# A change to a kernel

A Trainium2 kernel in raw Bass. Each change is traced through the code before it is run; then its result is given, and at the end why.

## The inputs

From the reference program:

~~~python
D_MODEL = 1024
BATCH = 1
SEQ = 512
DEPTH = 1
ROPE_THETA = 500000.0
NORM_EPS = 1e-6
BLOCK_Q = 128
MLA_HEADS = 8
MLA_NOPE_DIM = 64
MLA_ROPE_DIM = 32
MLA_QK_DIM = MLA_NOPE_DIM + MLA_ROPE_DIM
MLA_V_DIM = 64
MLA_Q_RANK = 384
MLA_KV_RANK = 256
MLA_WIDTH = MLA_HEADS * MLA_V_DIM
DIFF_HEADS = 4
DIFF_HEAD_DIM = 64
DIFF_V_DIM = 2 * DIFF_HEAD_DIM
DIFF_ROT_DIM = DIFF_HEAD_DIM // 4
DIFF_QK_WIDTH = DIFF_HEADS * 2 * DIFF_HEAD_DIM
DIFF_WIDTH = DIFF_HEADS * DIFF_V_DIM
N_BRANCHES = 2
IN_SIZES = (MLA_Q_RANK, MLA_KV_RANK, MLA_ROPE_DIM, DIFF_QK_WIDTH, DIFF_QK_WIDTH, DIFF_WIDTH, N_BRANCHES * D_MODEL)
IN_WIDTH = MLA_Q_RANK + MLA_KV_RANK + MLA_ROPE_DIM + 2 * DIFF_QK_WIDTH + DIFF_WIDTH + N_BRANCHES * D_MODEL
FFN_HIDDEN = ((-(-8 * D_MODEL // 3) + 255) // 256) * 256
CHUNK = 64
EPS = 1e-6
ATT_HEADS = 16
ATT_KV_HEADS = 2
HEAD_DIM = 64
ATT_GROUP = ATT_HEADS // ATT_KV_HEADS
ATT_WIDTH = ATT_HEADS * HEAD_DIM
KV_WIDTH = ATT_KV_HEADS * HEAD_DIM
def setup_inputs(seed=0):
    out = dict(first_inputs(seed))
    for name, value in second_inputs(seed + 1).items():
        if name != "x":
            out[name + "_2"] = value
    return out
def setup_inputs(seed=0):
    import zlib
    import numpy as np
    out = dict(_drawn_inputs(seed))
    spreads = {}
    factors = {'norm_mix_g': 3.063,
     'b_gate': 3.195,
     'mla_q_norm_g': 8.0,
     'mla_kv_norm_g': 8.0,
     'diff_lambda_k1': 8.0,
     'diff_lambda_q2': 8.0,
     'diff_subln_g': 6.647,
     'norm_ffn_g': 3.972,
     'norm_final_g': 2.842,
     'norm_g_2': 3.021,
     'b_merge_2': 24.562,
     'att_sinks_2': 64.0,
     'sg_b_2': 2.905,
     'sg_ln_g_2': 8.0,
     'sg_ln_b_2': 29.666}
    for name, (base, spread) in spreads.items():
        noise = np.random.default_rng([zlib.crc32(name.encode()), seed]).standard_normal(out[name].shape)
        drawn = base * np.exp(spread * noise) if base else spread * noise
        out[name] = __import__('jax').numpy.asarray(drawn.astype(out[name].dtype))
    for name, factor in factors.items():
        out[name] = (out[name] * factor).astype(out[name].dtype)
    return out
~~~

## The kernel

This version passes the check below. Parts that the changes do not touch are left out, as marked.

~~~python
import math
from contextlib import ExitStack
import concourse.bass as bass
from concourse import mybir
ALU = mybir.AluOpType
ACT = mybir.ActivationFunctionType
AX = mybir.AxisListType
F32 = mybir.dt.float32
F32R = mybir.dt.float32r
I32 = mybir.dt.int32
P = 128
S = 512
TT = S // P
# ... lines 14 to 19 left out
MQ = MN + MR
QR, KVR = 384, 256
LAT = QR + KVR + MR
DH, DD, DV = 4, 64, 128
# ... lines 24 to 29 left out
        ("norm_ffn_g", 8), ("norm_g_2", 8), ("b_merge_2", 16)]
ROW0 = {}
# ... lines 32 to 39 stand in the diff
_u = 0
for _n, _c in COUNTS:
    U0[_n] = _u
# ... lines 43 to 46 left out
def group_of(u):
    d = U0["down"]
    if u < d:
        return u
    if u < d + 12:
        return d + (u - d) // 3
# ... lines 53 to 83 stand in the diff
    return 2 * (g - sum(a < g for a in ACT_FREED)) + m + 1
def scaled_when(t, n, by_dve, by_act):
    d, a = 3 * (n - 1), 2 * (n - 1)
    return (((by_dve, d + 1),), ((by_act, a + 1),), ((by_dve, d + 2),), ((by_dve, d + 3), (by_act, a + 2)))[t]
def freed(u, m):
    return dve_freed(group_of(u), m)
def build(nc, A):
    with ExitStack() as ctx:
        def sem(name):
            return ctx.enter_context(nc.semaphore(name))
        def sems(names):
            return [sem(n) for n in names.split()]
        def keep(name, shape, dt=F32):
            return ctx.enter_context(nc.sbuf_tensor(name, shape, dt))
        def overlay(*tensors):
            with ExitStack() as sub:
                return [sub.enter_context(nc.sbuf_tensor(n, s, d)) for n, s, d in tensors]
# ... lines 101 to 114 left out
        tmp = keep("tmp", [P, 2, S])
        (rope_m, rope_d, pt) = overlay(("rope_m", [P, 2, S], F32), ("rope_d", [P, 2, S], F32), ("pt", [P, 2, S], F32))
        (p2, o_sb, o_sq) = overlay(("p2", [P, 2, S], F32), ("o_sb", [P, S], F32), ("o_sq", [P, S], F32))
        res = keep("res", [P, TT, D])
        (x_in, x_sc, rows, lamv, pos_i, pos_i2, pos_f, rt) = overlay(
            ("x_in", [P, TT, D], F32), ("x_sc", [P, TT, D], F32), ("rows", [P, P], F32), ("lamv", [P, 4, DD], F32),
            ("pos_i", [P, S], I32), ("pos_i2", [P, S], I32), ("pos_f", [P, 2, S], F32), ("rt", [P, 4, S], F32))
# ... lines 122 to 128 stand in the diff
            om_hi = b1keep("om_hi", [P, 4, S], F32R)
            om_lo = b1keep("om_lo", [P, 4, S], F32R)
            prob = b1keep("prob", [P, 4, S])
            with ExitStack() as sub:
                qm, km, vm = [sub.enter_context(nc.sbuf_tensor(n, s, F32)) for n, s in (
                    ("qm", [P, MH, S]), ("km", [P, MH, S]), ("vm", [P, TT, MH * MV]))]
            with ExitStack() as sub:
# ... lines 136 to 142 stand in the diff
                                         ("sl", [P, 2, S], F32), ("gf_b", [P, D], F32))
        (n_sc,) = overlay(("n_sc", [P, TT, D], F32))
        with ExitStack() as b2:
            def b2keep(name, shape, dt=F32):
                return b2.enter_context(nc.sbuf_tensor(name, shape, dt))
            def b2share(*tensors):
                with ExitStack() as sub:
                    return [sub.enter_context(nc.sbuf_tensor(n, s, d)) for n, s, d in tensors]
# ... lines 151 to 188 left out
        w_hi_made, w_lo_made, w_used = sems("w_hi_made w_lo_made w_used")
        first_bank_full, bank_free, bank_free_act = sems("first_bank_full bank_free bank_free_act")
        x_landed = [sem(f"x_landed{t}") for t in range(TT)]
        (rows_landed, pos_landed, lam_landed, freq_landed, sink_landed, res_landed, gf_landed, wg_landed,
         sgb_landed, ln_landed, fg_landed, out_written) = sems(
            "rows_landed pos_landed lam_landed freq_landed sink_landed res_landed gf_landed wg_landed "
            "sgb_landed ln_landed fg_landed out_written")
        (ident_made, consts_made, iota_made, cols_turned, cols_made) = sems(
            "ident_made consts_made iota_made cols_turned cols_made")
        dve_chain, act_chain, pool_chain = sems("dve_chain act_chain pool_chain")
        (norm_squared, rstd_made, norm_scaled, norm_scaled_act, norm_turned, norm_hi, norm_lo) = sems(
            "norm_squared rstd_made norm_scaled norm_scaled_act norm_turned norm_hi norm_lo")
        angle_ready, sincos_made, lam_summed, lam_exp = sems("angle_ready sincos_made lam_summed lam_exp")
# ... lines 202 to 207 stand in the diff
         diff_rinv_made) = sems(
            "diff_s_full diff_max_made diff_exp_made diff_p_ready diff_t_full diff_pt_made diff_pv_done "
            "diff_rinv_made")
        (o_copied, o_squared, diff_rstd_made, o_scaled, o_turned, od_hi_made, od_made) = sems(
            "o_copied o_squared diff_rstd_made o_scaled o_turned od_hi_made od_made")
        merged, merged_hi, merged_lo, h_hi_made, h_lo_made = sems("merged merged_hi merged_lo h_hi_made h_lo_made")
        x_gained, down_squared, x3_made = sems("x_gained down_squared x3_made")
        (q2_roped, q2_hi_made, q2_lo_made, k_roped, k_hi_made, k_lo_made, v_turned, v2_made, wg_turned, wg_made) = sems(
            "q2_roped q2_hi_made q2_lo_made k_roped k_hi_made k_lo_made v_turned v2_made wg_turned wg_made")
        (win_s_full, win_max_made, win_exp_made, win_t_full, win_pt_made, win_pv_done, z_tanh, sink_diff,
         sink_exp, a_kept, a_turned, a_gated, at_hi_made, at_lo_made) = sems(
            "win_s_full win_max_made win_exp_made win_t_full win_pt_made win_pv_done z_tanh sink_diff sink_exp "
            "a_kept a_turned a_gated at_hi_made at_lo_made")
        (gelu_made, vs_summed, vs_squared, vs_normed, mix_full, mix_gated, sg_hi_made, sg_lo_made) = sems(
            "gelu_made vs_summed vs_squared vs_normed mix_full mix_gated sg_hi_made sg_lo_made")
        (y_sum, y_hi_made, y_lo_made, fin_squared, fin_made, fin_made_act) = sems(
# ... lines 224 to 270 left out
        def _(sp):
            def load(u, s, src, k, w):
                dst = slot(stage, s, k, w)
                if len(src.shape) == 4:
                    dst = dst.rearrange("p k (h e) -> p k h e", h=src.shape[2])
# ... lines 276 to 279 left out
            def straight(u):
                if u >= 2:
                    sp.wait_ge(w_lo_made, u - 1)
                load(u, u % 2, *unit_source(u))
# ... lines 284 to 324 left out
            for u in range(U0["q2"], NU):
# ... lines 326 to 339 left out
                straight(u)
# ... lines 341 to 343 left out
                    sp.wait_ge(done, count)
                sp.dma_start(ov[:, t, :], res[:, t, :]).then_inc(out_written, 16)
            sp.wait_ge(out_written, 16 * TT)
        def landed_count(u):
            def dmas(v):
                return 3 if U0["qn"] <= v < U0["kn"] else 2 if U0["kn"] <= v < U0["gate_b"] else 1
            return 16 * sum(dmas(v) for v in range(u % 2, u + 1, 2))
        @block.gpsimd
        def _(pool):
            pool.memset(ident[:, :], 1.0).then_inc(pool_chain, 1)
            pool.memset(tmp[:, 0, 0:P], 0.0).then_inc(pool_chain, 1)
            pool.memset(tmp[:, 1, :], 0.0).then_inc(pool_chain, 1)
            pool.memset(halfpi, math.pi / 2).then_inc(pool_chain, 1)
            pool.iota(pos_i2[:, :], pattern=[[1, S]], base=0, channel_multiplier=0).then_inc(iota_made, 1)
# ... lines 358 to 368 left out
            G = nc.gpsimd
            linked = [4]
            def linked_after(ins):
# ... lines 372 to 377 stand in the diff
                linked_after(G.tensor_scalar(v, diff_ssq, 1.0 / DV, EPS, ALU.mult, ALU.add))
                if hd:
                    pool.wait_ge(o_scaled, TT * hd)
                linked_after(G.tensor_scalar(y.bitcast(I32), v.bitcast(I32), -0.5, float(0x5f3759df),
                                             ALU.mult, ALU.add))
                for step in range(3):
# ... lines 384 to 388 left out
                    else:
                        G.tensor_tensor(y, y, t, ALU.mult).then_inc(diff_rstd_made, 1)
                        pool.wait_ge(diff_rstd_made, hd + 1)
        @block.scalar
        def _(act):
            def hi(u):
# ... lines 395 to 399 left out
                nc.scalar.activation(w_hi[:, s, 0:k * w], stage[:, s, 0:k * w], ACT.Copy).then_inc(w_hi_made, 1)
            def bank(u, m):
                g = group_of(u)
                if m == 0:
                    act.wait_ge(first_bank_full, g + 1)
                else:
                    act.wait_ge(w_used, u + 1)
                return ps_mm[:, 2 * (g % 2) + m, :]
# ... lines 408 to 419 left out
            def norm_hi_chunk(row, base, k):
                act.wait_ge(norm_turned, base + k + 1)
                nc.scalar.activation(act_hi[:, k, :], side_bank(k), ACT.Copy,
                                     scale=col[:, ROW0[row] + k:ROW0[row] + k + 1]).then_inc(norm_hi, 1)
            def norm_hi_chunks(row, base):
# ... lines 425 to 432 stand in the diff
                                         ).then_inc(signal, 1)
            def half_scale(m, made, out, src, signal):
                act.wait_ge(rstd_made, made)
                t, n = ((1, D), (3, D // 2))[m]
                nc.scalar.activation(out[:, t, 0:n], src[:, t, 0:n], ACT.Copy, scale=rstd[:, t:t + 1]
# ... lines 438 to 458 left out
            for n, tab in enumerate((rope_m, rope_d, rope2)):
                act.wait_ge(angle_ready, n + 1)
                nc.scalar.activation(tab[:, 1, :], rt[:, 2, :], ACT.Sin).then_inc(act_chain, 1)
                nc.scalar.activation(tab[:, 0, :], rt[:, 3, :], ACT.Sin, scale=-1.0, bias=halfpi
                                     ).then_inc(sincos_made, 1)
# ... lines 464 to 466 left out
            act.wait_ge(bank_free, freed(2, 1))
# ... lines 468 to 483 left out
            for m in range(2):
                gate_bank(5, m, 4 + m)
            hi(7)
            for m in range(2):
                gate_bank(6, m, 6 + m)
            def spread_q(h):
                if h % 4 == 0:
# ... lines 491 to 497 stand in the diff
                    dst, i, scale = (qm, v - U0["qn"], MQ ** -0.5) if v < U0["qp"] else (km, v - U0["kn"], 1.0)
                    for m in range(2):
                        nc.scalar.activation(dst[0:MN, 4 * i + 2 * m + 1, :], bank(v, m)[MN:P, :],
                                             ACT.Copy, scale=scale).then_inc(nope_kept, 1)
                if v == U0["kn"] + 1 or v == U0["mv"]:
                    for h in range(2 * (v - U0["kn"]) - 2, 2 * (v - U0["kn"])):
                        spread_q(h)
            NP = 4 * MH
            for p in range(MLA_STEPS + 1):
                if p > LAG and (p - LAG - 1) % 4 == 3:
                    h = (p - LAG - 1) // 4
                    rr = slice((h % 2) * MV, (h % 2) * MV + MV)
                    act.wait_ge(pv_done, p - LAG)
                    nc.scalar.activation(om_hi[rr, h // 2, :], ps_o[rr, :], ACT.Copy).then_inc(o_hi_made, 1)
                if LAG <= p < NP + LAG:
# ... lines 513 to 517 left out
                    nc.scalar.activation(pt[:, q % 2, 0:n], ps_t[:, 0:n], ACT.Copy).then_inc(pt_made, 1)
# ... lines 519 to 526 left out
                                         bias=nmax[:, p % 4:p % 4 + 1],
                                         accum_out=rsum[:, p % 4:p % 4 + 1]).then_inc(exp_made, 1)
# ... lines 529 to 540 stand in the diff
                hd, r = (p - LAG - 4) // 4, (p - LAG - 4) % 4
                if 0 <= hd < DH and r == 0:
# ... lines 543 to 546 left out
                    for t in range(TT):
                        c = 4 * (hd % 2) + t
                        nc.scalar.activation(o_sb[:, t * P:(t + 1) * P], ps_o[:, t * P:(t + 1) * P], ACT.Copy,
                                             scale=diff_rinv[:, c:c + 1]).then_inc(o_copied, 1)
                if 0 <= hd < DH and r == 3:
                    act.wait_ge(o_turned, hd + 1)
                    nc.scalar.activation(od_hi[:, hd, :], ps_t[:, :], ACT.Copy,
                                         scale=col[:, ROW0["diff_subln_g"]:ROW0["diff_subln_g"] + 1]
                                         ).then_inc(od_hi_made, 1)
                if LAG <= p < NP + LAG:
# ... lines 557 to 561 left out
                    nc.scalar.activation(pt[:, q % 2, 0:n], ps_t[:, 0:n], ACT.Copy).then_inc(diff_pt_made, 1)
# ... lines 563 to 573 left out
                                             accum_out=diff_sum[:, c:c + 1]).then_inc(diff_exp_made, 1)
                if 0 <= hd < DH and r == 0:
# ... lines 576 to 581 stand in the diff
                if c % 2 and c < 7:
                    hi(U0["mrg_d"] + (c + 1) // 2 + 1)
                if c >= 0:
                    act.wait_ge(merged, c + 1)
                    nc.scalar.activation(act_hi[:, c, :], gates[:, c, :], ACT.Copy, scale=0.5).then_inc(merged_hi, 1)
            def hi_at(u, s, count, k, w):
                act.wait_ge(w_landed[s], count)
                act.wait_ge(w_used, u - 1)
                nc.scalar.activation(w_hi[:, s, 0:k * w], stage[:, s, 0:k * w], ACT.Copy).then_inc(w_hi_made, 1)
            uf = U0["ffn"]
            lc = {uf % 2: landed_count(uf - 2) + 16, (uf + 1) % 2: landed_count(uf - 1) + 16}
            for i in range(4):
# ... lines 594 to 598 left out
                for m in range(2):
                    act.wait_ge(bank_free, freed(u, m))
# ... lines 601 to 605 left out
            with act.Fori(0, KF // 2) as j:
                s0, s1 = uf % 2, (uf + 1) % 2
                hi_at(j * 2 + (uf + 1), s1, j * 16 + lc[s1], 8, 256)
                for m in range(2):
# ... lines 610 to 614 left out
                    nc.scalar.activation(sl[:, m, :], ps_mm[:, 2 * (uf % 2) + m, :], ACT.Silu
                                         ).then_inc(bank_free_act, 1)
# ... lines 617 to 661 left out
            def z_bank(u, m):
                if u > U0["zs"]:
                    act.wait_ge(bank_free, freed(u - 1, m))
                nc.scalar.activation(tmp[:, m, :], bank(u, m), ACT.Tanh, scale=0.5
                                     ).then_inc(z_tanh, 1)
# ... lines 667 to 671 left out
            for i in range(4):
                u = U0["za"] + i
                hi(u + 1)
                for m in range(2):
                    nc.scalar.activation(gz[:, 2 * i + m, :], bank(u, m), ACT.Silu).then_inc(bank_free_act, 1)
            NP = WIN_PIECES
            for p in range(WIN_STEPS + 1):
                if LAG <= p < NP + LAG:
# ... lines 680 to 683 left out
                    if q // 8:
                        nc.scalar.activation(pt2[:, q % 2, :], ps_t[:, :], ACT.Copy).then_inc(win_pt_made, 1)
# ... lines 686 to 699 left out
                                             bias=nm2[:, j:j + 1], accum_out=rs2[:, j:j + 1]
                                             ).then_inc(win_exp_made, 1)
# ... lines 702 to 709 stand in the diff
            for i in range(4):
                u = U0["u2"] + i
                hi(u + 1)
                for m in range(2):
                    c = 2 * i + m
                    act.wait_ge(bank_free, freed(u - 1, m))
# ... lines 716 to 718 left out
                for c in (2 * i, 2 * i + 1):
                    nc.scalar.activation(at_hi[:, c, :], gz[:, c, :], ACT.Copy).then_inc(at_hi_made, 1)
# ... lines 721 to 734 left out
            def sig_bank(u, m, dst, c, row):
                nc.scalar.activation(dst[:, c, :], bank(u, m), ACT.Sigmoid,
                                     bias=col[:, row:row + 1]).then_inc(bank_free_act, 1)
# ... lines 738 to 772 left out
        def _(dve):
# ... lines 774 to 781 left out
            def lo(u):
                s = u % 2
                src, k, w = unit_source(u)
                dve.wait_ge(w_hi_made, u + 1)
                V.tensor_tensor(w_lo[:, s, 0:k * w], stage[:, s, 0:k * w], w_hi[:, s, 0:k * w].bitcast(F32),
                                ALU.subtract).then_inc(w_lo_made, 1)
            def lo_half(u, h):
                s = u % 2
                src, k, w = unit_source(u)
                dve.wait_ge(w_hi_made, u + 1)
                n = k * w // 2
                ins = V.tensor_tensor(w_lo[:, s, h * n:(h + 1) * n], stage[:, s, h * n:(h + 1) * n],
                                      w_hi[:, s, h * n:(h + 1) * n].bitcast(F32), ALU.subtract)
                if h:
                    ins.then_inc(w_lo_made, 1)
            def bank(u, m):
                g = group_of(u)
                if m == 0:
                    dve.wait_ge(first_bank_full, g + 1)
                else:
                    dve.wait_ge(w_used, u + 1)
                return ps_mm[:, 2 * (g % 2) + m, :]
            def rsqrt_of(n, made=None, c0=0):
# ... lines 805 to 807 left out
                for step in range(3):
                    after(link(V.tensor_tensor(t, y, y, ALU.mult)))
                    after(link(V.scalar_tensor_tensor(out=t, in0=t, scalar=-0.5, in1=v, op0=ALU.mult, op1=ALU.mult)))
                    ins = V.scalar_tensor_tensor(out=y, in0=t, scalar=1.5, in1=y, op0=ALU.add, op1=ALU.mult)
# ... lines 812 to 861 left out
            for k in range(KD):
                dve.wait_ge(norm_hi, k + 1)
                ins = V.tensor_tensor(w_lo[:, 0, 256 * k:256 * k + 256], stage[:, 0, 256 * k:256 * k + 256],
# ... lines 865 to 931 left out
            swap8 = [i ^ 8 if i < 16 else i for i in range(32)]
# ... lines 933 to 945 left out
            def rope_bank(u, m, dst, tab, swap, scale=1.0, signal=None, count=None):
                src = bank(u, m)
                t = tmp[:, m, :]
                c0 = link(V.stream_shuffle(t, src, swap))
                V.scalar_tensor_tensor(out=dst, in0=src, scalar=scale, in1=tab[:, 0, :], op0=ALU.mult, op1=ALU.mult
                                       ).then_inc(bank_free, 1)
                after(c0)
                after(link(V.scalar_tensor_tensor(out=t, in0=t, scalar=scale, in1=tab[:, 1, :], op0=ALU.mult,
                                                  op1=ALU.mult)))
                dve.wait_ge(bank_free, freed(u, m))
                if signal is not None:
                    V.tensor_tensor(dst, dst, t, ALU.add).then_inc(signal, 1)
                    dve.wait_ge(signal, count)
                else:
                    after(link(V.tensor_tensor(dst, dst, t, ALU.add)))
            for u in range(U0["qn"], U0["mv"]):
                if u != U0["kn"]:
                    lo(u + 1)
                for m in range(2):
# ... lines 965 to 970 left out
                    if u < U0["qp"]:
                        i = u - U0["qn"]
                        dve.wait_ge(nope_kept, 2 * i + m + 1)
                        V.tensor_scalar(qm[0:MN, 4 * i + 2 * m, :], src[0:MN, :], MQ ** -0.5, None, ALU.mult
                                        ).then_inc(bank_free, 1)
                    else:
                        i = u - U0["kn"]
                        dve.wait_ge(nope_kept, 4 + 2 * i + m + 1)
                        V.tensor_copy(km[0:MN, 4 * i + 2 * m, :], src[0:MN, :]).then_inc(bank_free, 1)
            for i in range(2):
# ... lines 981 to 983 left out
                for m in range(2):
                    V.tensor_copy(vm[:, 2 * m:2 * m + 2, 256 * i:256 * i + 256], token_rows(bank(u, m), 256)
                                  ).then_inc(bank_free, 1)
            NP = 4 * MH
            for p in range(MLA_STEPS + 3):
# ... lines 989 to 1002 left out
                if 1 <= p <= NP:
# ... lines 1004 to 1007 left out
                    after(link(V.reciprocal(rinv[:, b:b + 1], rsum[:, b:b + 1])))
# ... lines 1009 to 1024 stand in the diff
                for m in range(2):
# ... lines 1026 to 1032 stand in the diff
                hd, r = (p - LAG - 4) // 4, (p - LAG - 4) % 4
                if 0 <= hd < DH and r == 3:
# ... lines 1035 to 1048 left out
                if 1 <= p <= NP:
# ... lines 1050 to 1056 left out
                    V.scalar_tensor_tensor(out=prob[:, b, 0:n], in0=p2[:, q % 2, 0:n],
                                           scalar=mix[:, b:b + 1], in1=prob[:, b, 0:n], op0=ALU.mult,
                                           op1=ALU.add).then_inc(diff_p_ready, 1)
# ... lines 1060 to 1062 left out
                if 0 <= hd < DH and r == 2:
                    dve.wait_ge(diff_rstd_made, hd + 1)
# ... lines 1065 to 1072 stand in the diff
                if c >= 0:
# ... lines 1074 to 1080 stand in the diff
                                           ).then_inc(merged_lo, 1)
                if c % 2 and c < 7:
                    lo(U0["mrg_d"] + (c + 1) // 2 + 1)
            def add_residual(m, ps, n0):
                r = res[:, 2 * m:2 * m + 2, bass.ds(n0, 256)]
                return V.tensor_tensor(r, token_rows(ps, 256), r, ALU.add)
# ... lines 1087 to 1092 left out
            for i in range(4):
# ... lines 1094 to 1098 left out
                for m in range(2):
                    add_residual(m, bank(u, m), 256 * i).then_inc(bank_free, 1)
# ... lines 1101 to 1103 left out
            with dve.Fori(0, KF // 2) as j:
                lo_at(j * 2 + (uf + 1), (uf + 1) % 2, 8, 256)
                lo_at(j * 2 + (uf + 2), uf % 2, 8, 256)
                for m in range(2):
# ... lines 1108 to 1111 left out
                    dve.wait_ge(bank_free_act, j * 2 + (m + 1))
                    V.tensor_tensor(sl[:, m, :], ps_mm[:, 2 * ((uf + 1) % 2) + m, :], sl[:, m, :], ALU.mult
                                    ).then_inc(bank_free, 1)
# ... lines 1115 to 1170 left out
            def z_bank(u, m, c, n):
                dve.wait_ge(z_tanh, n + 1)
                V.scalar_tensor_tensor(out=gu[:, c, :], in0=tmp[:, m, :], scalar=1.0, in1=bank(u, m), op0=ALU.add,
                                       op1=ALU.mult).then_inc(bank_free, 1)
# ... lines 1175 to 1199 left out
            for p in range(WIN_STEPS + 2):
                if p >= LAG + 2 and (p - LAG - 2) % 4 == 3 and p - LAG - 2 < NP:
# ... lines 1202 to 1204 left out
                    if g8 == 0:
                        dve.wait_ge(bank_free_act, act_freed(group_of(U0["za"]) + 3, 1))
# ... lines 1207 to 1226 left out
                if p >= LAG and (p - LAG) % 4 == 3 and p - LAG < NP:
# ... lines 1228 to 1230 left out
                    after(link(V.tensor_tensor(den2, rs2[:, jj:jj + 8], esink, ALU.add)))
                    after(link(V.reciprocal(rden2, den2)))
                if p >= LAG + 1 and (p - LAG - 1) % 4 == 3 and p - LAG - 1 < NP:
                    g8 = (p - LAG - 1) // 4
                    dve.wait_ge(win_pv_done, 4 * g8 + 4)
# ... lines 1236 to 1243 stand in the diff
            for i in range(4):
                u = U0["u2"] + i
                lo(u + 1)
                for m in range(2):
                    c = 2 * i + m
                    dve.wait_ge(gelu_made, c + 1)
                    V.scalar_tensor_tensor(out=gu[:, c, :], in0=tmp[:, m, :], scalar=0.5, in1=gu[:, c, :],
                                           op0=ALU.mult, op1=ALU.mult).then_inc(bank_free, 1)
# ... lines 1252 to 1255 left out
            for i in range(4):
                u = U0["vs"] + i
                lo(u + 1)
                for m in range(2):
                    dve.wait_ge(gelu_made, 8 + 2 * i + m + 1)
                    V.tensor_reduce(vsum[:, 4 * i + 2 * m:4 * i + 2 * m + 2],
                                    vs[:, 2 * m:2 * m + 2, 256 * i:256 * i + 256], AX.X, ALU.add
                                    ).then_inc(bank_free, 1)
            dve.wait_ge(bank_free, freed(U0["ga"] - 1, 1))
# ... lines 1265 to 1268 left out
            def layer_norm(t):
# ... lines 1270 to 1273 left out
                V.tensor_tensor(vs[:, t, :], vs[:, t, :], lnb_b[:, :], ALU.add).then_inc(vs_normed, 1)
# ... lines 1275 to 1332 left out
        def _(pe):
            T = nc.tensor
# ... lines 1335 to 1341 left out
            def unit(u, s, bank_slot, due, kind, k, w, acts, a=0, b=None, kacts=None, start=True, stop=True,
                     chunk_waits=None, w_by_chunk=False):
                per = 3 * k if kind == "F" else 6 * k
# ... lines 1345 to 1355 left out
                for i, n in enumerate(order):
# ... lines 1357 to 1369 left out
                    else:
# ... lines 1371 to 1375 left out
                        first = r == 0 if kacts is not None or chunk_waits is not None else r2 == 0
# ... lines 1377 to 1382 left out
                    elif i == full_at[0] and b >= per and stop:
                        ins.then_inc(first_bank_full, 1)
            acts_x = (act_hi, act_lo)
            def straight(u, kind, acts, a=0, b=None, chunk_waits=None, w_by_chunk=False):
                src, k, w = unit_source(u)
                g = group_of(u)
# ... lines 1389 to 1400 stand in the diff
                             start=True, stop=True)
            def turn_chunks(src, n, base):
# ... lines 1403 to 1419 left out
            T.transpose(ps_t[:, 0:NROWS], rows[0:NROWS, :], ident[0:NROWS, 0:NROWS]).then_inc(cols_turned, 1)
# ... lines 1421 to 1423 left out
            straight(0, "T", acts_x, chunk_waits=(norm_lo, 0), w_by_chunk=True)
# ... lines 1425 to 1449 left out
            pe.wait_ge(bank_free, freed(U0["mv"] - 1, 1))
            pe.wait_ge(kpe_spread, MH)
            NP = 4 * MH
            for p in range(MLA_STEPS):
# ... lines 1454 to 1464 left out
                q = p - LAG
                if q >= 0:
                    t = q % 4
                    pe.wait_ge(p_ready, q + 1)
                    if q >= 1:
                        pe.wait_ge(pt_made, q)
# ... lines 1471 to 1481 stand in the diff
                    rr = slice((h % 2) * MV, (h % 2) * MV + MV)
                    for j in range(t + 1):
# ... lines 1484 to 1493 stand in the diff
            for p in range(DIFF_STEPS):
                if p < NP:
# ... lines 1496 to 1505 left out
                if 0 <= q < NP:
# ... lines 1507 to 1510 left out
                    if q >= 7 and (q - 7) % 4 == 0:
                        pe.wait_ge(od_made, (q - 7) // 4 + 1)
# ... lines 1513 to 1519 stand in the diff
                    if t == 0 and h:
                        pe.wait_ge(o_copied, 4 * h)
                    for j in range(t + 1):
                        ins = T.matmul(ps_o[:, t * P:(t + 1) * P], pt[:, q % 2, j * P:(j + 1) * P],
                                       dv[:, j, h * DV:(h + 1) * DV], start=(j == 0), stop=(j == t))
# ... lines 1525 to 1532 left out
            for i in range(4):
                straight(U0["mrg_d"] + i, "F", (od_hi, od_lo), chunk_waits=(od_made, 0) if i == 0 else None)
            for i in range(4):
                straight(U0["out"] + i, "T", acts_x, chunk_waits=(merged_lo, 0) if i == 0 else None)
# ... lines 1537 to 1542 left out
            with pe.Fori(1, KF // 2) as j:
                for h in range(2):
                    def due(m):
                        if h == 0:
                            pe.wait_ge(bank_free_act, j * 2 + (m - 1))
                        else:
                            pe.wait_ge(bank_free, j * 2 + (freed(uf + 1, m) - 2))
                    unit(j * 2 + (uf + h), (uf + h) % 2, (uf + h) % 2, due, "F", 8, 256, acts_x)
            pe.wait_ge(bank_free_act, act_freed(group_of(U0["down"]) - 2, 1))
            pe.wait_ge(h_lo_made, sum(DOWN_K[:2]))
# ... lines 1553 to 1587 left out
            for p in range(WIN_STEPS):
# ... lines 1589 to 1608 left out
                if 0 <= q < NP:
# ... lines 1610 to 1616 left out
                    for e in range(2):
                        for kb in range(0 if q // 8 else 1, 2):
# ... lines 1619 to 1625 stand in the diff
                    pe.wait_ge(win_pt_made, min(q + 1, NP))
                    for c in range(4):
                        ins = T.transpose(ps_t[:, c * P:(c + 1) * P], a_tok[:, g8 % 2, c * P:(c + 1) * P], ident[:, :])
# ... lines 1629 to 1700 left out
~~~

## The check

Each version is built for the chip and then run in the instruction-level simulator with its race detector on. The run must end, and the outputs must be finite and agree with the reference within bounds. A version can fail by a data race, a semaphore race, a deadlock, NaN or inf, wrong values, a read of memory that it has not written, or a refusal by the build. The simulator fills memory that was never written with NaN and refuses most reads of bytes that still belong to an earlier tile. The race detector takes semaphore waits and drains, with what follows from them, as order. Queue order serves between TensorE's matmuls and transposes, except in the row-tile case below; on another engine it does not order a compute instruction's write after an earlier compute instruction's read, whatever the distance. It also counts as data races, when nothing orders them, two engines on one PSUM bank and 32-partition quadrant, reads included; two matmuls from different row tiles of one tiling mode into one bank and quadrant; and two Pool instructions in which different Q7 cores both read or both write the same 16 partitions, the cores being counted from each operand's start partition. A wait on an engine's compute instruction covers its earlier compute instructions. Most reads of SBUF or PSUM bytes last written under another tensor's name are refused, padding included.

## Change 1, to the kernel above

~~~diff
--- before.py
+++ after.py
@@ -32,8 +32,8 @@
 for _n, _c in ROWS:
     ROW0[_n] = sum(c for _, c in ROWS[:len(ROW0)])
 NROWS = sum(c for _, c in ROWS)
-COUNTS = [("lat", 3), ("gate_a", 4), ("qn", 2), ("qp", 1), ("kn", 2), ("mv", 2), ("gate_b", 4), ("dq", 2), ("dk", 2),
-          ("dv", 2), ("mrg_m", 4), ("mrg_d", 4), ("out", 4), ("ffn", 22), ("down", 12),
+COUNTS = [("lat", 3), ("gate_a", 4), ("qn", 2), ("qp", 1), ("kn", 2), ("mv", 2), ("dq", 2), ("dk", 2),
+          ("dv", 2), ("gate_b", 4), ("mrg_m", 4), ("mrg_d", 4), ("out", 4), ("ffn", 22), ("down", 12),
           ("q2", 4), ("kv2", 1), ("za", 4), ("zs", 4), ("u2", 4), ("vs", 4), ("ga", 4), ("att", 4), ("gs", 4),
           ("sgo", 4), ("wo", 4)]
 U0 = {}
@@ -53,31 +53,39 @@
     return u - 12 + DOWN_GROUPS
 def window_head(i, e):
     return 4 * (i // 2) + i % 2 + 2 * e
-ACT_FREED = ([group_of(U0[n]) + i for n in ("gate_a", "gate_b") for i in range(4)]
+ACT_FREED = ([group_of(U0["gate_a"]) + i for i in range(4)]
+             + [group_of(U0[n]) + i for n in ("dq", "dk") for i in range(2)]
+             + [group_of(U0["gate_b"]) + i for i in range(4)]
              + [group_of(U0["ffn"]) + 2 * j for j in range(KF // 2)]
              + [group_of(U0[n]) + i for n in ("za", "ga", "gs") for i in range(4)])
 LAG = 3
 class Stream:
-    def __init__(self, name, units, per, weights):
-        self.name, self.per = name, per
-        self.cuts = [units * per * sum(weights[:p]) // sum(weights) for p in range(len(weights) + 1)]
+    def __init__(self, first, per, weights):
+        self.first, self.per = first, per
+        total, begins = sum(per), [sum(per[:i]) for i in range(len(per))]
+        self.cuts = [total * sum(weights[:p]) // sum(weights) for p in range(len(weights) + 1)]
         def step_of(n):
             return next(p for p in range(len(weights)) if self.cuts[p + 1] > n)
+        self.begins = begins
         self.banks = {}
         self.starts = {}
-        for i in range(units):
-            self.starts[step_of(i * per)] = U0[name] + i
+        for i, (n0, n) in enumerate(zip(begins, per)):
+            self.starts[step_of(n0)] = first + i
             for m in range(2):
-                self.banks.setdefault(step_of(i * per + (m + 1) * per // 2 - 1) + 1, []).append((i, m))
+                self.banks.setdefault(step_of(n0 + (m + 1) * n // 2 - 1) + 1, []).append((first + i, m))
     def started(self, p):
         return self.starts.get(p)
+    def pieces(self, p):
+        a, b = self.cuts[p], self.cuts[p + 1]
+        return [(self.first + i, max(a, n0) - n0, min(b, n0 + n) - n0)
+                for i, (n0, n) in enumerate(zip(self.begins, self.per)) if a < b and n0 < b and a < n0 + n]
 MLA_STEPS = 4 * MH + LAG
-MLA_STREAM = Stream("gate_b", 4, 48, [0, 0, 1] + [2] * (MLA_STEPS - 3))
+MLA_STREAM = Stream(U0["dq"], [48] * 4, [0, 0, 1] + [2] * (MLA_STEPS - 3))
 DIFF_STEPS = 4 * DH + LAG + 4
-DIFF_STREAM = Stream("mrg_m", 4, 24, [2] * 4 * DH + [3] * LAG + [4, 4, 4, 0])
+DIFF_STREAM = Stream(U0["gate_b"], [48] * 4 + [24] * 4, [2] * 4 * DH + [3] * LAG + [4, 4, 4, 0])
 WIN_PIECES = 32
 WIN_STEPS = WIN_PIECES + LAG + 2
-WIN_STREAM = Stream("zs", 4, 48, [1] * WIN_STEPS)
+WIN_STREAM = Stream(U0["zs"], [48] * 4, [1] * WIN_STEPS)
 def act_freed(g, m):
     return 2 * sum(a < g for a in ACT_FREED) + m + 1
 def dve_freed(g, m):
@@ -122,7 +130,8 @@
         with ExitStack() as b1:
             def b1keep(name, shape, dt=F32):
                 return b1.enter_context(nc.sbuf_tensor(name, shape, dt))
-            gates = b1keep("gates", [P, 16, S])
+            gates = b1keep("gates", [P, 8, S])
+            dq, dk = [b1keep(n, [P, TT, S]) for n in ("dq", "dk")]
             with ExitStack() as sub:
                 lt_hi = sub.enter_context(nc.sbuf_tensor("lt_hi", [P, 5, S], F32R))
                 lt_lo = sub.enter_context(nc.sbuf_tensor("lt_lo", [P, 5, S], F32R))
@@ -136,7 +145,8 @@
                 sub.enter_context(nc.sbuf_tensor("pad_lat", [P, MH, S], F32))
                 lat = sub.enter_context(nc.sbuf_tensor("lat", [P, TT, LAT], F32))
             with ExitStack() as sub:
-                dq, dk, dv = [sub.enter_context(nc.sbuf_tensor(n, [P, TT, S], F32)) for n in ("dq", "dk", "dv")]
+                gates_b = sub.enter_context(nc.sbuf_tensor("gates_b", [P, 8, S], F32))
+                dv = sub.enter_context(nc.sbuf_tensor("dv", [P, TT, S], F32))
                 od_hi = sub.enter_context(nc.sbuf_tensor("od_hi", [P, DH, S], F32R))
                 od_lo = sub.enter_context(nc.sbuf_tensor("od_lo", [P, DH, S], F32R))
         (h_hi, h_lo, sl, gf_b) = overlay(("h_hi", [P, KF, S], F32R), ("h_lo", [P, KF, S], F32R),
@@ -202,6 +212,7 @@
         (lat_squared, lat_scaled, lat_turned, lat_hi, lat_lo, kpe_spread) = sems(
             "lat_squared lat_scaled lat_turned lat_hi lat_lo kpe_spread")
         nope_kept, qp_roped, q_spread = sems("nope_kept qp_roped q_spread")
+        d_swapped, d_roped = sems("d_swapped d_roped")
         (s_full, max_made, exp_made, p_ready, t_full, pt_made, pv_done, o_hi_made, o_free) = sems(
             "s_full max_made exp_made p_ready t_full pt_made pv_done o_hi_made o_free")
         (diff_s_full, diff_max_made, diff_exp_made, diff_p_ready, diff_t_full, diff_pt_made, diff_pv_done,
@@ -372,6 +383,14 @@
                 linked[0] += 1
                 ins.then_inc(pool_chain, 1)
                 pool.wait_ge(pool_chain, linked[0])
+            for n in range(8):
+                dst = (dq, dk)[n // 4][:, n % 4, :]
+                t = tmp[:, n % 2, :]
+                pool.wait_ge(d_swapped, n + 1)
+                pool.wait_ge(sincos_made, 2)
+                linked_after(G.tensor_tensor(dst, dst, rope_d[:, 0, :], ALU.mult))
+                linked_after(G.tensor_tensor(t, t, rope_d[:, 1, :], ALU.mult))
+                G.tensor_tensor(dst, dst, t, ALU.add).then_inc(d_roped, 1)
             v, y, t = diff_var, diff_rstd, diff_nt
             for hd in range(DH):
                 pool.wait_ge(o_squared, TT * (hd + 1))
@@ -425,8 +444,12 @@
                 for k in range(KD):
                     norm_hi_chunk(row, base, k)
             def gate_bank(u, m, c):
-                nc.scalar.activation(gates[:, c, :], bank(u, m), ACT.Tanh, scale=0.5,
+                nc.scalar.activation((gates, gates_b)[c // 8][:, c % 8, :], bank(u, m), ACT.Tanh, scale=0.5,
                                      bias=hcol[:, ROW0["b_gate"] + c:ROW0["b_gate"] + c + 1]).then_inc(bank_free_act, 1)
+            def diff_bank(u, m):
+                n = 2 * (u - U0["dq"]) + m
+                dst, scale = ((dq, DD ** -0.5), (dk, 1.0))[n // 4]
+                nc.scalar.activation(dst[:, n % 4, :], bank(u, m), ACT.Copy, scale=scale).then_inc(bank_free_act, 1)
             def scale_tiles(out, src, c0=0, signal=norm_scaled_act):
                 for t, n in ((1, D), (3, D // 2)):
                     nc.scalar.activation(out[:, t, 0:n], src[:, t, 0:n], ACT.Copy, scale=rstd[:, c0 + t:c0 + t + 1]
@@ -491,7 +514,7 @@
                     act.wait_ge(qp_roped, h // 4 + 1)
                 nc.scalar.activation(qm[MN:MQ, h, :], prob[32 * (h % 4):32 * (h % 4) + 32, 2 + h // 4, :],
                                      ACT.Copy).then_inc(q_spread, 1)
-            for u in range(U0["qn"] + 1, U0["gate_b"] + 1):
+            for u in range(U0["qn"] + 1, U0["dq"] + 1):
                 hi(u)
                 v = u - 1
                 if v < U0["qp"] or U0["kn"] <= v < U0["mv"]:
@@ -529,12 +552,12 @@
                 if p < 2:
                     spread_q(4 + 2 * p)
                     spread_q(5 + 2 * p)
-                for i, m in MLA_STREAM.banks.get(p, ()):
-                    gate_bank(U0["gate_b"] + i, m, 8 + 2 * i + m)
+                for u, m in MLA_STREAM.banks.get(p, ()):
+                    diff_bank(u, m)
                 for h in range(2):
                     if MLA_STREAM.started(p - 1 - h) is not None:
                         hi_half(MLA_STREAM.started(p - 1 - h) + 1, h)
-            for u in range(U0["dq"] + 1, U0["mrg_m"] + 1):
+            for u in range(U0["dv"] + 1, U0["gate_b"] + 1):
                 hi(u)
             NP = 4 * DH
             for p in range(DIFF_STEPS + 1):
@@ -576,6 +599,9 @@
                     for t in range(TT):
                         act.wait_ge(o_copied, 4 * hd + t + 1)
                         squares(o_sb[:, t * P:(t + 1) * P], o_sq[:, t * P:(t + 1) * P], diff_ssq[:, t:t + 1], o_squared)
+                for u, m in DIFF_STREAM.banks.get(p, ()):
+                    if u < U0["mrg_m"]:
+                        gate_bank(u, m, 8 + 2 * (u - U0["gate_b"]) + m)
                 if DIFF_STREAM.started(p - 1) is not None:
                     hi(DIFF_STREAM.started(p - 1) + 1)
             for c in range(-1, 8):
@@ -702,8 +728,8 @@
                 if p >= 1 and (p - 1) % 4 == 3 and p - 1 < NP:
                     act.wait_ge(sink_diff, (p - 1) // 4 + 1)
                     nc.scalar.activation(esink, dsink, ACT.Exp).then_inc(sink_exp, 1)
-                for i, m in WIN_STREAM.banks.get(p, ()):
-                    z_bank(U0["zs"] + i, m)
+                for u, m in WIN_STREAM.banks.get(p, ()):
+                    z_bank(u, m)
                 for h in range(2):
                     if WIN_STREAM.started(p - 1 - h) is not None:
                         hi_half(WIN_STREAM.started(p - 1 - h) + 1, h)
@@ -1009,16 +1035,16 @@
                     V.tensor_scalar(prob[:, b, 0:n], prob[:, b, 0:n], rinv[:, b:b + 1], None, ALU.mult
                                     ).then_inc(p_ready, 1)
                 if p < 2:
-                    lo_half(U0["gate_b"], p)
+                    lo_half(U0["dq"], p)
+                for u, m in MLA_STREAM.banks.get(p, ()):
+                    n = 2 * (u - U0["dq"]) + m
+                    dve.wait_ge(bank_free_act, act_freed(group_of(u), m))
+                    if n >= 2:
+                        dve.wait_ge(d_roped, n - 1)
+                    V.stream_shuffle(tmp[:, n % 2, :], (dq, dk)[n // 4][:, n % 4, :], swap8).then_inc(d_swapped, 1)
                 for h in range(2):
                     if MLA_STREAM.started(p - 3 - h) is not None:
                         lo_half(MLA_STREAM.started(p - 3 - h) + 1, h)
-            for name, dst in (("dq", dq), ("dk", dk)):
-                for i in range(2):
-                    u = U0[name] + i
-                    lo(u + 1)
-                    for m in range(2):
-                        rope_bank(u, m, dst[:, 2 * i + m, :], rope_d, swap8, DD ** -0.5 if name == "dq" else 1.0)
             for i in range(2):
                 u = U0["dv"] + i
                 lo(u + 1)
@@ -1026,7 +1052,8 @@
                     V.tensor_copy(dv[:, 2 * m:2 * m + 2, 256 * i:256 * i + 256], token_rows(bank(u, m), 256)
                                   ).then_inc(bank_free, 1)
             def gated(u, m, c):
-                V.scalar_tensor_tensor(out=gates[:, c, :], in0=gates[:, c, :], scalar=1.0, in1=bank(u, m),
+                g = (gates, gates_b)[c // 8][:, c % 8, :]
+                V.scalar_tensor_tensor(out=g, in0=g, scalar=1.0, in1=bank(u, m),
                                        op0=ALU.add, op1=ALU.mult).then_inc(bank_free, 1)
             NP = 4 * DH
             for p in range(DIFF_STEPS + 1):
@@ -1065,8 +1092,9 @@
                     for t in range(TT):
                         V.tensor_scalar(o_sb[:, t * P:t * P + P], o_sb[:, t * P:t * P + P], diff_rstd[:, t:t + 1], None,
                                         ALU.mult).then_inc(o_scaled, 1)
-                for i, m in DIFF_STREAM.banks.get(p, ()):
-                    gated(U0["mrg_m"] + i, m, 2 * i + m)
+                for u, m in DIFF_STREAM.banks.get(p, ()):
+                    if u >= U0["mrg_m"]:
+                        gated(u, m, 2 * (u - U0["mrg_m"]) + m)
                 if DIFF_STREAM.started(p - 2) is not None:
                     lo(DIFF_STREAM.started(p - 2) + 1)
             for c in range(-1, 8):
@@ -1074,7 +1102,7 @@
                     u, m = U0["mrg_d"] + c // 2, c % 2
                     gated(u, m, 8 + c)
                     dve.wait_ge(bank_free, freed(u, m))
-                    V.tensor_tensor(gates[:, c, :], gates[:, c, :], gates[:, 8 + c, :], ALU.add).then_inc(merged, 1)
+                    V.tensor_tensor(gates[:, c, :], gates[:, c, :], gates_b[:, c, :], ALU.add).then_inc(merged, 1)
                     dve.wait_ge(merged_hi, c + 1)
                     V.scalar_tensor_tensor(out=act_lo[:, c, :], in0=gates[:, c, :], scalar=0.5,
                                            in1=act_hi[:, c, :].bitcast(F32), op0=ALU.mult, op1=ALU.subtract
@@ -1236,8 +1264,9 @@
                     V.tensor_tensor(a_tok[:, g8 % 2, :].rearrange("p (h n) -> p h n", h=8),
                                     ps_o[:, :].rearrange("p (h n) -> p h n", h=8),
                                     rden2.unsqueeze(2).broadcast_to([P, 8, AD]), ALU.mult).then_inc(a_kept, 1)
-                for i, m in WIN_STREAM.banks.get(p, ()):
-                    z_bank(U0["zs"] + i, m, 2 * i + m, 2 * i + m)
+                for u, m in WIN_STREAM.banks.get(p, ()):
+                    n = 2 * (u - U0["zs"]) + m
+                    z_bank(u, m, n, n)
                 for h in range(2):
                     if WIN_STREAM.started(p - 3 - h) is not None:
                         lo_half(WIN_STREAM.started(p - 3 - h) + 1, h)
@@ -1389,12 +1418,8 @@
                 unit(u, u % 2, g % 2, lambda m: bank_due(g, m), kind, k, w, acts, a, b,
                      chunk_waits=chunk_waits, w_by_chunk=w_by_chunk)
             def stream(st, p, acts):
-                a, b = st.cuts[p], st.cuts[p + 1]
-                while a < b:
-                    i = a // st.per
-                    e = min(b, (i + 1) * st.per)
-                    straight(U0[st.name] + i, "F", acts, a - i * st.per, e - i * st.per)
-                    a = e
+                for u, a, b in st.pieces(p):
+                    straight(u, "F", acts(u), a, b)
             def keep_warm(n):
                 for _ in range(n):
                     T.matmul(ps_o[:, :], ident_r[:, :], window_r[:, :, :].rearrange("p e n -> p (e n)"),
@@ -1471,11 +1496,11 @@
                     for j in range(t + 1):
                         ins = T.transpose(ps_t[:, j * P:(j + 1) * P], prob[:, q % 4, j * P:(j + 1) * P], ident[:, :])
                     ins.then_inc(t_full, 1)
-                stream(MLA_STREAM, p, acts_x)
+                stream(MLA_STREAM, p, lambda u: acts_x)
                 if q >= 0:
                     h, t = q // 4, q % 4
                     if q == 0:
-                        pe.wait_ge(bank_free, freed(U0["gate_b"] - 1, 1))
+                        pe.wait_ge(bank_free, freed(U0["dq"] - 1, 1))
                     pe.wait_ge(pt_made, q + 1)
                     if t == 0 and h:
                         pe.wait_ge(o_free, h)
@@ -1484,10 +1509,10 @@
                         ins = T.matmul(ps_o[rr, t * P:(t + 1) * P], vm[:, j, h * MV:(h + 1) * MV],
                                        pt[:, q % 2, j * P:(j + 1) * P], start=(j == 0), stop=(j == t))
                     ins.then_inc(pv_done, 1)
-            for name, kind in (("dq", "F"), ("dk", "F"), ("dv", "T")):
-                for i in range(2):
-                    straight(U0[name] + i, kind, acts_x)
-            pe.wait_ge(bank_free, freed(U0["mrg_m"] - 1, 1))
+            for i in range(2):
+                straight(U0["dv"] + i, "T", acts_x)
+            pe.wait_ge(d_roped, 8)
+            pe.wait_ge(bank_free, freed(U0["dv"] + 1, 1))
             pe.wait_ge(o_free, MH)
             om = (om_hi, om_lo)
             NP = 4 * DH
@@ -1513,7 +1538,7 @@
                     for j in range(t + 1):
                         ins = T.transpose(ps_t[:, j * P:(j + 1) * P], prob[:, q % 4, j * P:(j + 1) * P], ident[:, :])
                     ins.then_inc(diff_t_full, 1)
-                stream(DIFF_STREAM, p, om)
+                stream(DIFF_STREAM, p, lambda u: om if u >= U0["mrg_m"] else acts_x)
                 if 0 <= q < NP:
                     h, t = q // 4, q % 4
                     pe.wait_ge(diff_pt_made, q + 1)
@@ -1619,7 +1644,7 @@
                             c = (2 * e + kb) * P
                             ins = T.transpose(ps_t[:, c:c + P], prob2[:, q % 4, c:c + P], ident[:, :])
                     ins.then_inc(win_t_full, 1)
-                stream(WIN_STREAM, p, acts_x)
+                stream(WIN_STREAM, p, lambda u: acts_x)
                 if q >= 4 and q % 4 == 0:
                     g8 = (q - 4) // 4
                     pe.wait_ge(a_kept, g8 + 1)
~~~

### Trace

**Step 1. The diff in order.**
- COUNTS: gate_b moves behind dv. Units become lat 0-2, gate_a 3-6, qn 7-8, qp 9, kn 10-11, mv 12-13, dq 14-15, dk 16-17, dv 18-19, gate_b 20-23, mrg_m 24-27. Before, gate_b was 14-17 and dq began at 18.
- ACT_FREED: dq and dk groups added, freed through bank_free_act.
- Stream: takes a first unit and a list of sizes; `pieces` replaces the loop in PE `stream`.
- Memory: gates shrinks to 8 chunks, dq and dk become b1 tensors, gates_b is new beside dv, od_hi and od_lo.
- Semaphores d_swapped and d_roped.
- Pool: eight rope trips on dq, dk, tmp and rope_d.
- ACT: `gate_bank` picks gates or gates_b; `diff_bank` is new; gate_b banks move to the DIFF loop; hi ranges change.
- DVE: shuffles into tmp, rope loops removed, `gated` and the merge use gates_b.
- PE: dq and dk are streamed in MLA, gate_b in DIFF; a new wait on d_roped, and the two bank_free waits are rewritten.
- WIN: renamed arguments only.

**Step 2. Memory layout.** Per partition, from the b1 base, gates was 32 KiB. Now gates 0-16, dq 16-24, dk 24-32 make the same total. om_hi 32-40, om_lo 40-48, prob 48-56 stay. qm is 56-72, km 72-88, vm 88-96. In the last group gates_b is 56-72, dv 72-80, od_hi 80-88, od_lo 88-96. There is no growth. dq and dk no longer share bytes with qm, so they may be written during MLA. gates_b is written by ACT after `first_bank_full` of unit 20, which PE signals after all MLA score matmuls; a wait on PE covers those earlier reads of qm.

**Step 3. Does Stream cut correctly?** MLA: total 192, weights 1 + 2·32 = 65, the first two steps zero. Cuts are 0, 0, 0, 2, 8 and so on up to 192. Unit 14 starts at step 2. A piece crossing 48 yields (14, a, 48) and (15, 0, rest), as the old loop did. DIFF: 4·48 + 4·24 = 288 items, units 20 to 27, with `om` from unit 24 on and `acts_x` before. The last step has weight 0 and an empty piece list. act_hi is rewritten only after `merged`, behind all gate_b matmuls. This part holds.

**Step 4. Pool rope: operands and order.** Trip 0: ACT writes dq[:,0] from its bank and increments bank_free_act. DVE waits `act_freed(group_of(u), m)`, shuffles into tmp[:,0] and increments d_swapped to 1. Pool waits for 1, multiplies dst and tmp with rope_d, each `linked_after`, adds and increments d_roped. All operands are in SBUF, so Pool may access them. Trip 2: DVE waits `d_roped, n - 1` = 1, so trip 0 has finished with tmp[:,0]. Trip 7 waits for 6, which covers trip 5 on tmp[:,1]. Pool's dst multiply follows the shuffle's read through d_swapped. PE waits `d_roped, 8` before reading dq and dk. rope_d lies under o_sb and o_sq, which ACT writes only in DIFF, behind that same PE wait. The scale is applied before the rotation, which is linear, so the value stands.

**Step 5. Do the bank counts follow?** act_freed counts ACT_FREED groups below g: gate_a 4, then dq 0-1 and dk 0-1 give 8 to 15 before unit 18, then gate_b continues at 16. The list stays in unit order, and ACT issues those banks in that order. dv goes to DVE. PE's `freed(U0["dv"] + 1, 1)` is the last dv copy. `freed(U0["dq"] - 1, 1)` is the last mv bank. These agree.

**Step 6. Other printed uses of U0["gate_b"].** The move changes the meaning of every bound written with this name. One is printed and is not in the diff:
`return 3 if U0["qn"] <= v < U0["kn"] else 2 if U0["kn"] <= v < U0["gate_b"] else 1`.
Before, the middle range was 10-13, meaning kn and mv. Now it is 10-19, so the six units of dq, dk and dv also count as two DMAs each. In the passing code these same units counted one DMA each, and the sum had to equal what landed.

**Step 7. Does SP issue two DMAs for them now?** The printed `straight(u)` makes one call, `load(u, u % 2, *unit_source(u))`. The SP loops at 284-324 are left out, and no hunk touches them. If dq, dk and dv still go through `straight`, each adds 16. If a left-out loop ran to U0["gate_b"] with kn's double load, the counts might match, but that loop would have been written for kn and mv, whose contraction is KVR = 256 (k = 2), while dq streams 48 = 6·8 matmuls, k = 8. The lines are not visible, so this remains open; the visible helper says one.

**Step 8. Follow the count.** Slot 0, units 0, 2, ..., 14: four single units (0, 2, 4, 6), unit 8 with 3, 10 and 12 with 2 each, and 14 now with 2. The sum is 13, so 208. With single loads the semaphore holds 12·16 = 192 after unit 14. The next load on slot 0 is unit 16, and `straight` makes SP wait `w_lo_made, u - 1` = 15, meaning unit 14 was already split. `hi`'s wait is left out (395-399). If it uses landed_count, ACT waits for 208 before w_hi of unit 14, DVE `lo_half(U0["dq"], 0)` waits `w_hi_made, 15`, and SP waits for w_lo_made: a cycle.

**Step 9. A use that is fully printed.** For the FFN, `lc = {uf % 2: landed_count(uf - 2) + 16, ...}` feeds `hi_at(..., j * 16 + lc[s1], 8, 256)`, which does `act.wait_ge(w_landed[s], count)`. dq, dk and dv give three units per slot, so each slot's count is 48 too high. That wait needs three later loads on the slot, while each FFN load should wait until its slot was split. So even if `hi` counted otherwise, the FFN loop would stall. Only double loads for the six units would avoid both.

**Step 10. Weighing.** Memory, the streams, the Pool handoff and the bank counts hold. The stale bound in `landed_count` is the one contradiction: ACT is expected to wait for a DMA count that SP reaches only after ACT has proceeded, first at unit 14. The forecast is a deadlock, with the reservation that the SP loads of these units are not printed.

Verdict before the run: it deadlocks (chance of passing: 14 in 100).

### Result

The version deadlocked.

~~~text
DeadlockException: Deadlock detected!
simulate(): machine quiescent with 22 timeline(s) still parked — deadlock:
  core 0 I-112: parked on SemWait { wait: SyncWait { sync_type: semaphore, id: 103, ant_name: Some("w_lo_made"), wait_mode: sem_ge_imm, wait_value: Some(15), wait_reg: None }, receive_overhead_ns: 0 }
  core 0 I-2506: parked on SemWait { wait: SyncWait { sync_type: semaphore, id: 102, ant_name: Some("w_hi_made"), wait_mode: sem_ge_imm, wait_value: Some(15), wait_reg: None }, receive_overhead_ns: 7 }
  core 0 I-357: parked on SemWait { wait: SyncWait { sync_type: semaphore, id: 152, ant_name: Some("d_swapped"), wait_mode: sem_ge_imm, wait_value: Some(1), wait_reg: None }, receive_overhead_ns: 8 }
[cut]
~~~

## Trying a fix

Steps 6 to 9 found it: `landed_count` still ends its double-load range at `U0["gate_b"]`. DVE's `w_hi_made` 15 for unit 14, the `w_lo_made` 15 wait and Pool's `d_swapped` 1 fit that stop. ACT's line is likely among those cut. The bound must be `U0["dq"]`.

~~~diff
--- before.py
+++ after.py
@@ -358,5 +358,5 @@
         def landed_count(u):
             def dmas(v):
-                return 3 if U0["qn"] <= v < U0["kn"] else 2 if U0["kn"] <= v < U0["gate_b"] else 1
+                return 3 if U0["qn"] <= v < U0["kn"] else 2 if U0["kn"] <= v < U0["dq"] else 1
             return 16 * sum(dmas(v) for v in range(u % 2, u + 1, 2))
         @block.gpsimd
~~~

The double range becomes units 10 to 13 again, so slot 0 expects 12 loads, 192, at unit 14, and both FFN counts drop by 48. No buffer or semaphore changes. The risk is a left-out SP loop that also ends at `U0["gate_b"]`, or a race in the Pool rope or the overlays that the deadlock hid. The printed waits cover the handoffs, so a pass is likely. Chance of passing: 82 in 100.

The patched version passed the check.

The pass confirms that the range bound was the whole of what the check refused, and that no second fault which the check can find lay behind it. The left-out SP loops that the forecast named as a risk needed no edit. The patch cures the fault, adds no order and gives up no part of the change, and no printed line needs a further mend. The patched version was not run on a chip.

## Why change 1 failed

The rule comes from the code: a wait on `w_landed` for a unit must ask for exactly what the DMAs of that slot add up to and including that unit. Before the change gate_b directly followed mv, so a range that ended at its name ended where the double loads did. Only that adjacency protected the line. A chip would hang too, since the wait asks for increments that no issued DMA makes; the Trainium skill's "Debugging Trainium Hangs" lists an unsatisfiable semaphore wait as a usual cause (not run).

The trace in hindsight. The forecast of the trace was right, and steps 6 to 8 decided it. Step 5 is false in its values: "give 8 to 15 before unit 18, then gate_b continues at 16". `act_freed` adds `m + 1`, so dq and dk give 9 to 16 and gate_b begins at 17. Its finding that the counts stay in order holds.

Steps 7 and 8 rested on left-out lines, the SP loops and the wait in `hi`. The deadlock, with the one-line repair that passes, settles both: dq, dk and dv load once each, and the count for unit 14 was too high. The second stall named in step 9 has the same cause and is absent from the patched version.

To carry over. When units are reordered in a table, search the unchanged code for every range that begins or ends at a moved unit's name, and recount the semaphore values computed from it against the loads really issued.
